# A change to a kernel

A Trainium2 kernel in raw Bass. Each change is traced through the code before it is run; then its result is given, and at the end why.

## The inputs

From the reference program:

~~~python
D_MODEL = 1024
BATCH = 1
SEQ = 256
DEPTH = 2
CHUNK = 64
EPS = 1e-6
N_BRANCHES = 2
D_CONV = D_MODEL
CONV_KERNEL = 31
D_POOL = D_MODEL
POOL_WINDOWS = (2, 4, 8, 16)
N_POOL_GROUPS = len(POOL_WINDOWS)
POOL_GROUP = D_POOL // N_POOL_GROUPS
D_IN = 2 * D_CONV + D_POOL + N_BRANCHES * D_MODEL
N_MOD = 6
PEER_HEADS = 8
PEER_NKEYS = 128
PEER_EXPERTS = PEER_NKEYS * PEER_NKEYS
PEER_DKEY = 256
PEER_DHALF = PEER_DKEY // 2
PEER_TOPK = 16
PEER_BLOCK = 128
kernel_name = "hybrid_gated_conv_pool_peer_encoder"
_drawn_inputs = setup_inputs
def setup_inputs(seed: int = 0) -> dict:
    key = jax.random.key(seed)
    ks = jax.random.split(key, 24)
    f32 = jnp.float32
    L, D = DEPTH, D_MODEL
    nrm = lambda k, shape, s: jax.random.normal(k, shape, f32) * s
    return {
        "x": nrm(ks[0], (BATCH, SEQ, D), 1.0),
        "c": nrm(ks[1], (BATCH, D), 1.0),
        "ada_w": nrm(ks[2], (L, D, N_MOD * D), 0.5 * D ** -0.5),
        "ada_b": nrm(ks[3], (L, N_MOD * D), 0.02),
        "norm1_g": 1.0 + nrm(ks[4], (L, D), 0.05),
        "w_in": nrm(ks[5], (L, D, D_IN), D ** -0.5),
        "b_in": nrm(ks[6], (L, D_IN), 0.02),
        "conv_w": nrm(ks[7], (L, CONV_KERNEL, D_CONV), CONV_KERNEL ** -0.5),
        "conv_b": nrm(ks[8], (L, D_CONV), 0.02),
        "conv_ln_g": 1.0 + nrm(ks[9], (L, D_CONV), 0.05),
        "conv_ln_b": nrm(ks[10], (L, D_CONV), 0.02),
        "w_conv_out": nrm(ks[11], (L, D_CONV, D), D_CONV ** -0.5),
        "pool_w": nrm(ks[12], (L, N_POOL_GROUPS, POOL_GROUP, POOL_GROUP), POOL_GROUP ** -0.5),
        "pool_scale": 0.5 + nrm(ks[13], (L, D_POOL), 0.1),
        "w_out": nrm(ks[14], (L, D, D), D ** -0.5),
        "b_out": nrm(ks[15], (L, D), 0.02),
        "norm2_g": 1.0 + nrm(ks[16], (L, D), 0.05),
        "peer_wq": nrm(ks[17], (L, D, PEER_HEADS * PEER_DKEY), D ** -0.5),
        "peer_keys": nrm(ks[18], (L, PEER_HEADS, 2, PEER_NKEYS, PEER_DHALF), PEER_DHALF ** -0.5),
        "peer_u": nrm(ks[19], (L, PEER_EXPERTS, D), D ** -0.5),
        "peer_v": nrm(ks[20], (L, PEER_EXPERTS, D), 1.0),
        "final_g": 1.0 + nrm(ks[21], (D,), 0.05),
    }
def setup_inputs(seed=0):
    import zlib
    import numpy as np
    out = dict(_drawn_inputs(seed))
    spreads = {}
    factors = {'b_in': 3.423, 'conv_b': 2.781, 'conv_ln_b': 3.377}
    for name, (base, spread) in spreads.items():
        noise = np.random.default_rng([zlib.crc32(name.encode()), seed]).standard_normal(out[name].shape)
        drawn = base * np.exp(spread * noise) if base else spread * noise
        out[name] = __import__('jax').numpy.asarray(drawn.astype(out[name].dtype))
    for name, factor in factors.items():
        out[name] = (out[name] * factor).astype(out[name].dtype)
    return out
~~~

## The kernel

This version passes the check below. Parts that the changes do not touch are left out, as marked.

~~~python
import numpy as np
import concourse.bass as bass
from concourse import mybir
from concourse.alu_op_type import AluOpType as ALU
from contextlib import ExitStack
F32 = mybir.dt.float32
F32R = mybir.dt.float32r
U32 = mybir.dt.uint32
ACT = mybir.ActivationFunctionType
AX = mybir.AxisListType
P = 128
D = 1024
T = 256
DEPTH = 2
KD = D // P
KP = 3
KV = KD - KP
TT = T // P
TAPS = 31
PADC = TAPS - 1
WINDOWS = (2, 4, 8, 16)
PADP = 16
HEADS = 8
HP = 2 * HEADS
NKEYS = 128
TOPK = 16
CHUNKS = NKEYS
EPS = 1e-6
NEG = -3.0e38
SLOTS = 4
SLOT = 2048
SEC = 1024
NB = SEC // SLOTS
CPS = 2
CSEC = SLOTS * CPS
USECS = CHUNKS // CSEC
N_ADA, N_IN = 6, 5
S_ADA01 = 0
S_X = 2
S_CO = 10
S_OUT = 11
S_Y = 12
S_Q1 = 14
S_U = 15
S_V = S_U + USECS
N_SEC = S_V + USECS
W_IN, W_CO, W_OUT, W_Q, N_W = 0, 16, 24, 32, 48
X_SECTIONS = ((("in", 0), ("in", 1), ("ada", 8), ("ada", 9)),
              (("in", 2), ("in", 3), ("in", 4), ("in", 5)),
              (("ada", 10), ("ada", 11), ("in", 6), ("in", 7)),
              (("in", 8), ("in", 9), ("ada", 12), ("ada", 13)),
              (("in", 10), ("in", 11), ("in", 12), ("in", 13)),
              (("ada", 14), ("ada", 15), ("in", 14), ("in", 15)),
              (("in", 16), ("in", 17), ("ada", 16), ("ada", 17)),
              (("in", 18), ("in", 19), ("ada", 18), ("ada", 19)))
X_PLACE = {block: (S_X + i, s) for i, slots in enumerate(X_SECTIONS) for s, block in enumerate(slots)}
def place(n):
    if n < W_CO:
        return X_PLACE["in", n // 2]
    if n < W_Q:
        return (S_CO if n < W_OUT else S_OUT), n % 8 // 2
    if n < W_Q + KD:
        return S_Y + (n - W_Q) // 4, n % 4 // 2
    return S_Q1, n % 8 // 2
V_N1, V_BIN, V_CB, V_LG, V_LB, V_PS, V_BO, V_N2 = 0, 8, 48, 56, 64, 72, 80, 88
ROWS_A = 96
V_ADAB, V_C, V_FG = ROWS_A, ROWS_A + 48, ROWS_A + 56
ROWS_B = 64
NVEC = ROWS_A + ROWS_B
M_SH1, M_SC1, M_G1, M_SH2, M_SC2, M_G2 = (KD * i for i in range(6))
TG = 4
NTG = T // TG
TB = 8
TV = 2
def build(nc, x, c, ada_w, ada_b, norm1_g, w_in, b_in, conv_w, conv_b, conv_ln_g, conv_ln_b, w_conv_out,
          pool_w, pool_scale, w_out, b_out, norm2_g, peer_wq, peer_keys, peer_u, peer_v, final_g, out):
    ctx = ExitStack()
    with ctx:
        def sb(name, shape, dt=F32, stack=ctx):
            return stack.enter_context(nc.sbuf_tensor(name, shape, dt))
        def sem(name):
            return ctx.enter_context(nc.semaphore(name))
        ring = sb("ring", [P, SLOTS, SLOT])
# ... lines 84 to 99 left out
        ps = ctx.enter_context(nc.psum_tensor("ps", [P, 8, 512], F32))
        def tile(j):
            return ps[:, j % 4, 0:T]
        def co_tile(j):
            return ps[:, 4 + j % 2, 0:T]
        def pair(j):
            return ps[:, j // 2, (j % 2) * T:(j % 2 + 1) * T]
        def weight_tile(s, j):
            return ring[:, s, :].rearrange("p (k n) -> p k n", k=KD)[:, :, (j % 2) * P:(j % 2 + 1) * P]
        def by_group(v):
            return v.rearrange("p (k n) -> p k n", k=KD)
# ... lines 111 to 116 left out
        u_pad = sb("u_pad", [P, KD, PADC + T], stack=mix)
# ... lines 118 to 125 left out
        gate_a, gate_b, q_t = gates_q[:, 0:KD, :], gates_q[:, KD:2 * KD, :], gates_q
        pool_out = sb("pool_out", [P, KD, T], stack=mix)
        val_y = sb("val_y", [P, KD, T], stack=mix)
        keys_n = scaled[:, :, :].rearrange("p k (a n) -> p (k a) n", a=2)
        xn = val_y
        tap_p = scaled[:, 0:2 * KP, :].rearrange("p (b k) t -> p b k t", b=2)
        ada_acc = pool_out[:, :, :].rearrange("p (b k) t -> p b (k t)", b=2)
        ada_acc5 = u_pad[:, :, :].rearrange("p k t -> p (k t)")[:, 0:SEC]
        pw = sb("pw", [P, KD, 2 * P], stack=mix)
        cw_n = sb("cw_n", [124, 2, P], stack=mix)
        cw = sb("cw", [P, 2 * 124], stack=mix)
        root = sb("root", [P, T], stack=mix)
        rs = sb("rs", [P, T], stack=mix)
        rows = sb("rows", [P, 2 * DEPTH, P], stack=mix)
# ... lines 140 to 142 left out
        part = ExitStack()
        h_hi = sb("h_hi", [P, KD, T], F32R, stack=part)
        h_lo = sb("h_lo", [P, KD, T], F32R, stack=part)
        part.close()
# ... lines 147 to 151 left out
        R0 = 96 * T
        def tail(at, n, dt=F32):
            v = gs[:, R0 + at:R0 + at + n]
            return v if dt is F32 else v.bitcast(dt)
# ... lines 156 to 192 left out
        ada_part = sem("ada_part")
        ada_mm = sem("ada_mm")
# ... lines 195 to 204 left out
        y_out = sem("y_out")
# ... lines 206 to 219 left out
        pool_mm = sem("pool_mm")
        pool_ready = sem("pool_ready")
# ... lines 222 to 251 left out
        def kview(w):
            return w.rearrange("l (k p) n -> l p k n", p=P)
        ada_v, in_v, co_v, wo_v, wq_v = (kview(w) for w in (ada_w, w_in, w_conv_out, w_out, peer_wq))
# ... lines 255 to 258 left out
        def slot_done(eng, s, l, section, i=0):
            eng.wait_ge(slot_read[s], (l * N_SEC + i) + (section + 2))
        passed = sem("passed")
        def wait_alone(eng, semaphore, value):
            eng.wait_ge(semaphore, value)
            eng.sem_inc(passed, 1)
        block = ctx.enter_context(nc.Block())
        @block.sync
        def _(sp):
            sp.dma_start(val_y[:, :, :].rearrange("p (a k) t -> p a (k t)", a=TT),
                         x[0].rearrange("(a p) d -> p a d", p=P)).then_inc(x_in, 16)
            def load(l, first, i, s, dst, src):
                sp.wait_ge(slot_read[s], (l * N_SEC + i) + (first + 1))
                sp.dma_start(dst, src).then_inc(ring_full[s], 16)
            def stream(l, first, count, source):
                with sp.Fori(0, count) as i:
                    for s in range(SLOTS):
                        load(l, first, i, s, *source(i, s))
            def columns(l, w):
                return lambda i, s: (ring[:, s, :].rearrange("p (k n) -> p k n", k=KD),
                                     w[l, :, :, bass.ds(i * SEC + s * NB, NB)])
            def experts(l, w):
                return lambda i, s: (ring[:, s, :].rearrange("p (c d) -> p c d", c=CPS),
                                     w[l, :, bass.ds(i * CSEC + s * CPS, CPS), :])
            with sp.Fori(0, DEPTH) as l:
                def mixed(first, count, w, sixth):
                    with sp.Fori(0, count) as i:
                        for s in range(SLOTS):
                            src, at = (w, 0) if s < 2 else (ada_v, sixth * SEC)
                            load(l, first, i, s, ring[:, s, :].rearrange("p (k n) -> p k n", k=KD),
                                 src[l, :, :, bass.ds(i * (2 * NB) + (at + s % 2 * NB), NB)])
                def plain(first, w, section):
                    for s in range(SLOTS):
                        load(l, first, 0, s, *columns(l, w)(section, s))
                stream(l, S_ADA01, 2, columns(l, ada_v))
                for i, slots in enumerate(X_SECTIONS):
                    for s, (which, b) in enumerate(slots):
                        w = in_v if which == "in" else ada_v
                        load(l, S_X + i, 0, s, ring[:, s, :].rearrange("p (k n) -> p k n", k=KD),
                             w[l, :, :, b * NB:(b + 1) * NB])
                plain(S_CO, co_v, 0)
                plain(S_OUT, wo_v, 0)
                mixed(S_Y, 2, wq_v, 5)
                plain(S_Q1, wq_v, 1)
                stream(l, S_U, USECS, experts(l, u_v))
                stream(l, S_V, USECS, experts(l, v_v))
            sp.wait_ge(fin_ready, 2)
            sp.dma_start(out[0].rearrange("(a p) d -> p a d", p=P), o_sb).then_inc(out_done, 16)
            sp.wait_ge(out_done, 16)
        @block.gpsimd
        def _(pool):
            pool.memset(ident[:, :], 0.0)
# ... lines 311 to 320 left out
            with pool.Fori(0, DEPTH) as l:
# ... lines 322 to 333 left out
                pool.drain()
                def window(dst, src, g, lo, shift):
                    k = 2 * g
                    end = PADP + T
                    pool.tensor_tensor(dst[:, k:KD, lo:end], src[:, k:KD, lo:end],
                                       src[:, k:KD, lo - shift:end - shift], ALU.add)
                    pool.drain()
# ... lines 341 to 363 left out
                def away_rows(i, n):
                    pool.wait_ge(hot2_ready, (l * NTG + i * TB) + (n + 1))
                    pool.tensor_tensor(
                        away[:, n % 2, :, :], iota[:, :].unsqueeze(1).broadcast_to([P, TG, P]),
                        idx_t[:, 2, bass.ds(i * (TB * TG) + n * TG, TG)].unsqueeze(2).broadcast_to([P, TG, P]),
                        ALU.subtract).then_inc(away_ready, 1)
                def weight_turn(i, last=False):
                    for n in range(TB):
                        if not (last and n == TB - 1):
                            away_rows(i, n + 1)
                        pool.wait_ge(hot1_eq, (l * NTG + i * TB) + (n + 1))
                        pool.tensor_tensor(
                            hot1[:, n % 2, TV:TG, :], hot1[:, n % 2, TV:TG, :],
                            idx_t[:, 1, bass.ds(i * (TB * TG) + n * TG + TV, TG - TV)].unsqueeze(2).broadcast_to(
                                [P, TG - TV, P]), ALU.mult).then_inc(hot1_weighted, 1)
# ... lines 379 to 383 left out
        def _(act):
            for l in range(DEPTH):
                at = 0
                for w, n in ((norm1_g, 8), (b_in, 40), (conv_b, 8), (conv_ln_g, 8), (conv_ln_b, 8),
                             (pool_scale, 8), (b_out, 8), (norm2_g, 8)):
                    act.dma_start(rows[at:at + n, 2 * l, :], w[l].rearrange("(r p) -> r p", p=P)).then_inc(rows_in, 16)
                    at += n
                act.dma_start(rows[0:48, 2 * l + 1, :], ada_b[l].rearrange("(r p) -> r p", p=P)).then_inc(rows_in, 16)
# ... lines 392 to 399 left out
            def norm_root(l, n, per):
                act.activation(sq[:, :, :], x_t[:, :, :], ACT.Square).then_inc(sq_ready, 1)
                act.wait_ge(mean_mm, l * per + n)
                act.activation(root[:, :], ps[:, 6, 0:T], ACT.Sqrt, bias=eps[:, 0:1]).then_inc(root_ready, 1)
# ... lines 404 to 416 left out
            def square(l, j):
                act.wait_ge(x_sum, l * KD + (j + 1))
                act.activation(sq[:, j, :], x_t[:, j, :], ACT.Square).then_inc(sq2_ready, 1)
            def round_w(l, n):
                section, s = place(n)
                if n % 2 == 0:
                    act.wait_ge(ring_full[s], l * (N_SEC * 16) + (section + 1) * 16)
                act.wait_ge(part_mm, l * N_W + (n + 1))
                act.activation(by_group(st_hi[:, n % 2, :]), weight_tile(s, n), ACT.Copy).then_inc(w_hi, 1)
            with act.Fori(0, DEPTH) as l:
                act.wait_ge(x_ready, l + 1)
                for i in range(2):
                    act.dma_start(cw_n[:, i, :], cw_v[l, 124 * i:124 * i + 124, :]).then_inc(small_in, 16)
                for i in range(2):
                    act.dma_start(keys_n[:, KD * i:KD * (i + 1), :],
                                  keys_v[l, :, KD * i:KD * (i + 1), :]).then_inc(small_in, 16)
                act.dma_start(pw[:, :, :], pw_v[l]).then_inc(small_in, 16)
                norm_root(l, 1, 3)
                act.wait_ge(mod_ready, l * 3 + 1)
                act.wait_ge(xn_ready, l + 1)
                for k in range(KD):
                    act.activation(h_hi[:, k, :], xn[:, k, :], ACT.Identity, bias=mod[:, M_SH1 + k:M_SH1 + k + 1],
                                   scale=amp[:, 0, k:k + 1]).then_inc(h_hi_ready, 1)
                round_w(l, 0)
                act.wait_ge(h_ready, l * KD + KD)
                for i, (dst, func) in enumerate(((val_y, ACT.Identity), (sq, ACT.Sigmoid), (p_pad, ACT.Identity),
                                                 (gate_a, ACT.Sigmoid), (gate_b, ACT.Sigmoid))):
                    for j in range(KD):
                        n = i * KD + j
                        if n < W_CO:
                            if n + 1 < W_CO:
                                round_w(l, n + 1)
                            act.wait_ge(part_mm, l * N_W + (n + 3))
                        elif j % 2 == 0:
                            section, s = X_PLACE["in", n // 2]
                            slot_done(act, s, l, section)
                        o = dst[:, j, PADP:PADP + T] if i == 2 else dst[:, j, :]
                        act.activation(o, tile(j), func,
                                       bias=lv[:, V_BIN + n:V_BIN + n + 1]).then_inc(z_out, 1)
                        if n >= W_CO:
                            for tap in (2 * (n - W_CO), 2 * (n - W_CO) + 1):
                                tap_product(l, tap)
                for k in range(KD):
# ... lines 460 to 468 left out
                for n in range(W_CO + 1, W_OUT + 1):
                    round_w(l, n)
                act.wait_ge(mod_ready, l * 3 + 2)
                for j in range(KD):
                    if j + 1 < KD:
                        round_w(l, W_OUT + j + 1)
                    act.wait_ge(part_mm, l * N_W + (W_OUT + j + 3))
                    act.activation(scaled[:, j, :], tile(j), ACT.Identity, bias=g1b[:, j:j + 1],
                                   scale=mod[:, M_G1 + j:M_G1 + j + 1]).then_inc(res_ready, 1)
                    if j:
                        square(l, j - 1)
                square(l, KD - 1)
                act.wait_ge(mean_mm, l * 3 + 3)
                act.activation(root[:, :], ps[:, 6, 0:T], ACT.Sqrt, bias=eps[:, 0:1]).then_inc(root_ready, 1)
                for k in range(KD):
                    act.wait_ge(scaled_ready, l * (2 * KD) + (KD + k + 1))
                    act.activation(h_hi[:, k, :], scaled[:, k, :], ACT.Identity,
                                   bias=mod[:, M_SH2 + k:M_SH2 + k + 1]).then_inc(h_hi_ready, 1)
                round_w(l, W_Q)
                for j in range(HP):
                    if j + 1 < HP:
                        round_w(l, W_Q + j + 1)
                    act.wait_ge(part_mm, l * N_W + (W_Q + j + 3))
                    act.activation(q_t[:, j, :], tile(j), ACT.Copy).then_inc(q_out, 1)
                act.wait_ge(score_mm, l * TT + 2)
                act.activation(scores[:, HP * P:2 * HP * P].rearrange("p (b n) -> p b n", n=512),
                               ps[:, 4:8, :], ACT.Copy).then_inc(score_a, 1)
                def round_u(sec, n):
                    sec, n = sec + n // CSEC, n % CSEC
                    cc, b = sec * CSEC + n, n % 2
                    if b == 0:
                        act.wait_ge(ut_mm, (l * (CHUNKS // 2) + sec * (CSEC // 2)) + (n // 2 + 1))
                    else:
                        slot_done(act, n // CPS, l, S_U, sec)
                    act.wait_ge(s_mm, (l * CHUNKS + cc) + 1)
                    act.activation(st_hi[:, b, :].rearrange("p (a n) -> p a n", a=2),
                                   ps[:, 2 * b:2 * b + 2, :], ACT.Copy).then_inc(ut_hi, 1)
                def gelu(cc, b):
                    act.wait_ge(s_mm, (l * CHUNKS + cc) + 3)
                    act.activation(gs[:, bass.ds(cc * T, T)], ps[:, 4 + b, 0:T], ACT.Gelu).then_inc(s_act, 1)
                def u_section(i, last=False):
                    for n in range(CSEC):
                        if not (last and n == CSEC - 1):
                            round_u(i, n + 1)
                        gelu(i * CSEC + n, n % 2)
# ... lines 514 to 547 left out
        def _(dve):
# ... lines 549 to 557 left out
            def norm_scale(l, n, gain):
                dve.wait_ge(root_ready, n)
                dve.reciprocal(rs[:, :], root[:, :])
                dve.drain()
                for k in range(KD):
                    dve.scalar_tensor_tensor(scaled[:, k, :], x_t[:, k, :], gain(k), rs[:, :], ALU.mult,
                                             ALU.mult).then_inc(scaled_ready, 1)
            wait_alone(dve, c_ready, 1)
            with dve.Fori(0, DEPTH) as l:
                dve.wait_ge(x_ready, l + 1)
                dve.tensor_copy(lv[:, :], vecs[:, bass.ds(l * NVEC, NVEC)])
                dve.memset(u_pad[:, :, 0:PADC], 0.0)
                def ada_steps(section, s, dst, ks=range(KD)):
                    o = dst.rearrange("p (s n) -> p s n", s=2)
                    for k in ks:
                        w = ring[:, s:s + 2, k * NB:(k + 1) * NB]
                        if k == 0:
                            dve.wait_ge(ring_full[s], l * (N_SEC * 16) + (section + 1) * 16)
                            dve.wait_ge(ring_full[s + 1], l * (N_SEC * 16) + (section + 1) * 16)
                            last = dve.tensor_scalar(o, w, c_act[:, 0:1], None, ALU.mult)
                        else:
                            dve.drain()
                            last = dve.scalar_tensor_tensor(o, w, c_act[:, k:k + 1], o, ALU.mult, ALU.add)
                        if k == KD - 1:
                            last.then_inc(slot_read[s], 1)
                            dve.drain().then_inc(slot_read[s + 1], 1)
                            dve.drain().then_inc(ada_part, 1)
                def ada_half(a, q):
                    acc = ada_acc5 if a == 5 else ada_acc[:, a % 2, :]
                    return acc[:, q * 2 * NB:(q + 1) * 2 * NB]
                def ada_between(n, at, section, s, dst):
                    if at <= n < at + 4:
                        ada_steps(section, s, dst, (2 * (n - at), 2 * (n - at) + 1))
                def rest_w(n):
                    section, s = place(n)
                    dve.wait_ge(w_hi, l * N_W + (n + 1))
                    dve.tensor_tensor(by_group(st_lo[:, n % 2, :]), weight_tile(s, n),
                                      by_group(st_hi[:, n % 2, :]).bitcast(F32),
                                      ALU.subtract).then_inc(slot_read[s] if n % 2 else w_lo, 1)
                def take_mod(a0, a1):
                    dve.wait_ge(ada_mm, l * (2 * N_ADA) + 2 * a1)
                    dve.tensor_tensor(mod[:, a0 * KD:a1 * KD], ps[:, 7, a0 * KD:a1 * KD],
                                      lv[:, V_ADAB + a0 * KD:V_ADAB + a1 * KD], ALU.add)
                    dve.drain()
                ada_steps(S_ADA01, 0, ada_half(0, 0))
                ada_steps(S_ADA01, 2, ada_half(0, 1))
                ada_steps(S_ADA01 + 1, 0, ada_half(1, 0))
                dve.wait_ge(root_ready, l * 3 + 1)
                dve.reciprocal(rs[:, :], root[:, :]).then_inc(rs_ready, 1)
                ada_steps(S_ADA01 + 1, 2, ada_half(1, 1))
                dve.wait_ge(setup_mm, l + 1)
                dve.tensor_copy(cw[:, :], ps[:, 4, 0:2 * 124])
                dve.tensor_copy(keys_t[:, :, :].rearrange("p (b c) n -> p b (c n)", c=4), ps[:, 0:4, :]).then_inc(setup_ready, 1)
                take_mod(0, 2)
                dve.scalar_tensor_tensor(amp[:, 0, :], mod[:, M_SC1:M_SC1 + KD], 1.0, lv[:, V_N1:V_N1 + KD], ALU.add,
                                         ALU.mult).then_inc(mod_ready, 1)
                dve.drain()
                dve.wait_ge(xn_ready, l + 1)
                for k in range(KD):
                    dve.tensor_scalar(h[:, k, :], xn[:, k, :], amp[:, 0, k:k + 1],
                                      mod[:, M_SH1 + k:M_SH1 + k + 1], ALU.mult, ALU.add).then_inc(h_ready, 1)
                dve.drain()
                for k in range(KD):
                    dve.wait_ge(h_hi_ready, l * (2 * KD) + (k + 1))
                    last = dve.tensor_tensor(h_lo[:, k, :], h[:, k, :], h_hi[:, k, :].bitcast(F32), ALU.subtract)
                last.then_inc(x_lo_ready, 1)
                for n in range(W_CO):
                    rest_w(n)
                    ada_between(n, 1, *X_PLACE["ada", 8], ada_half(2, 0))
                    ada_between(n, 9, *X_PLACE["ada", 10], ada_half(2, 1))
                for j in range(KD):
                    dve.wait_ge(z_out, l * (N_IN * KD) + (4 + KD + j + 1))
                    dve.tensor_tensor(u_pad[:, j, PADC:PADC + T], val_y[:, j, :], sq[:, j, :], ALU.mult).then_inc(glu_ready, 1)
                dve.drain()
                for k in range(KV):
                    dve.tensor_scalar(conv[:, k, :], u_pad[:, k, 0:T], cw[:, k:k + 1],
                                      lv[:, V_CB + k:V_CB + k + 1], ALU.mult, ALU.add)
                for first, end, a, q in ((1, 6, 3, 0), (6, 14, 3, 1), (14, 22, 4, 0), (22, 28, 4, 1),
                                         (28, TAPS - 1, None, None)):
                    with dve.Fori(first, end) as tap:
                        dve.drain()
                        for k in range(KV):
                            dve.scalar_tensor_tensor(conv[:, k, :], u_pad[:, k, bass.ds(tap, T)],
                                                     cw[:, bass.ds(tap * KD + k, 1)], conv[:, k, :], ALU.mult, ALU.add)
                    if a:
                        if (a, q) == (4, 0):
                            dve.wait_ge(ada_mm, l * (2 * N_ADA) + 6)
                        ada_steps(*X_PLACE["ada", 4 * a + 2 * q], ada_half(a, q))
                dve.drain()
                for k in range(KV):
                    dve.scalar_tensor_tensor(conv[:, k, :], u_pad[:, k, TAPS - 1:TAPS - 1 + T],
                                             cw[:, (TAPS - 1) * KD + k:(TAPS - 1) * KD + k + 1], conv[:, k, :],
                                             ALU.mult, ALU.add).then_inc(conv_ready, 1)
                dve.wait_ge(cen_mm, l + 1)
                for k in range(KD):
                    dve.tensor_tensor(conv[:, k, :], conv[:, k, :], ps[:, 5, 0:T], ALU.subtract).then_inc(cen_ready, 1)
                dve.wait_ge(root_ready, l * 3 + 2)
                dve.reciprocal(rs[:, :], root[:, :])
                dve.drain()
                for k in range(KD):
                    dve.tensor_tensor(scaled[:, k, :], conv[:, k, :], rs[:, :], ALU.mult).then_inc(scaled_ready, 1)
                rest_w(W_CO)
                for k in range(KD):
                    dve.wait_ge(conv_act, l * KD + (k + 1))
                    dve.tensor_copy(h_hi[:, k, :], conv[:, k, :]).then_inc(x_hi_ready, 1)
                dve.drain()
                dve.tensor_tensor(h_lo[:, :, :], conv[:, :, :], h_hi[:, :, :].bitcast(F32), ALU.subtract).then_inc(x_lo_ready, 1)
                for j in range(KD):
                    if j % 2 == 0:
# ... lines 667 to 670 left out
                for j in range(KD):
                    if j + 1 < KD:
                        rest_w(W_CO + j + 1)
                    dve.wait_ge(part_mm, l * N_W + (W_CO + j + 3))
                    dve.tensor_tensor(val_y[:, j, :], co_tile(j), gate_a[:, j, :], ALU.mult).then_inc(y_out, 1)
                    dve.drain()
                    dve.tensor_tensor(val_y[:, j, :], val_y[:, j, :], pool_out[:, j, :], ALU.add)
                    dve.drain()
                    dve.tensor_copy(y_hi[:, j, :], val_y[:, j, :]).then_inc(x_hi_ready, 1)
                    dve.drain()
                    last = dve.tensor_tensor(y_lo[:, j, :], val_y[:, j, :], y_hi[:, j, :].bitcast(F32), ALU.subtract)
                last.then_inc(x_lo_ready, 1)
                rest_w(W_OUT)
                take_mod(2, 5)
                dve.tensor_tensor(g1b[:, :], mod[:, M_G1:M_G1 + KD], lv[:, V_BO:V_BO + KD], ALU.mult)
                dve.scalar_tensor_tensor(amp[:, 1, :], mod[:, M_SC2:M_SC2 + KD], 1.0, lv[:, V_N2:V_N2 + KD],
                                         ALU.add, ALU.mult).then_inc(mod_ready, 1)
                for j in range(KD):
                    if j + 1 < KD:
                        rest_w(W_OUT + j + 1)
                    dve.wait_ge(res_ready, l * KD + (j + 1))
                    dve.tensor_tensor(x_t[:, j, :], x_t[:, j, :], scaled[:, j, :], ALU.add).then_inc(x_sum, 1)
                norm_scale(l, l * 3 + 3, lambda k: amp[:, 1, k:k + 1])
                for k in range(KD):
                    dve.wait_ge(h_hi_ready, l * (2 * KD) + (KD + k + 1))
                    last = dve.scalar_tensor_tensor(h_lo[:, k, :], scaled[:, k, :], mod[:, M_SH2 + k:M_SH2 + k + 1],
                                                    h_hi[:, k, :].bitcast(F32), ALU.add, ALU.subtract)
                last.then_inc(x_lo_ready, 1)
                for n in range(HP):
                    rest_w(W_Q + n)
                    ada_between(n, 2, S_Y, 2, ada_half(5, 0))
                    ada_between(n, 6, S_Y + 1, 2, ada_half(5, 1))
                take_mod(5, 6)
                dve.drain().then_inc(mod_ready, 1)
                dve.wait_ge(score_mm, l * TT + 1)
                dve.tensor_copy(scores[:, 0:HP * P].rearrange("p (b n) -> p b n", n=512), ps[:, 0:4, :]).then_inc(score_v, 1)
                wait_alone(dve, score_a, l + 1)
                def rest_u(cc, b):
                    dve.wait_ge(ut_hi, (l * CHUNKS + cc) + 3)
                    dve.tensor_tensor(st_lo[:, b, :].rearrange("p (a n) -> p a n", a=2), ps[:, 2 * b:2 * b + 2, :],
                                      st_hi[:, b, :].bitcast(F32).rearrange("p (a n) -> p a n", a=2),
                                      ALU.subtract).then_inc(ut_lo, 1)
                def top16(values, spare, n_idx):
                    dve.max(best_v[:, 0:8], values)
                    dve.drain()
                    dve.match_replace(out=spare, in_to_replace=best_v[:, 0:8], in_values=values, imm_value=NEG)
                    dve.max_index(n_idx[:, 0:8], best_v[:, 0:8], values)
                    dve.drain()
                    dve.max(best_v[:, 8:16], spare)
                    dve.drain()
                    dve.max_index(n_idx[:, 8:16], best_v[:, 8:16], spare)
                    dve.drain()
# ... lines 723 to 783 left out
                with dve.Fori(12, USECS) as i:
                    for n in range(CSEC):
                        rest_u(i * CSEC + n, n % 2)
                def own_rows(first, n):
                    dve.drain()
                    dve.tensor_copy(own[:, :, 0:n], idx_t[:, 0:2, bass.ds(first, n)])
                    dve.drain()
                def hot_rows(n):
                    dve.tensor_tensor(
                        hot1[:, n % 2, TV:TG, :], iota[:, :].unsqueeze(1).broadcast_to([P, TG - TV, P]),
                        own[:, 0, n * TG + TV:(n + 1) * TG].unsqueeze(2).broadcast_to([P, TG - TV, P]),
                        ALU.is_equal).then_inc(hot1_eq, 1)
                    for k in range(TV):
                        t = n * TG + k
                        last = dve.tensor_scalar(hot1[:, n % 2, k, :], iota[:, :], own[:, 0, t:t + 1],
                                                 own[:, 1, t:t + 1], ALU.is_equal, ALU.mult)
                    last.then_inc(hot1_ready, 1)
                def weigh(g, b):
                    dve.wait_ge(w_mm, (l * NTG + g) + 3)
                    acts = gs[:, :].rearrange("p (c t) -> p t c", t=T)[:, bass.ds(g * TG, TG), :]
                    dve.tensor_tensor(acts, acts, ps[:, b, :].rearrange("p (t c) -> p t c", t=TG),
                                      ALU.mult).then_inc(w_used, 1)
# ... lines 806 to 841 left out
        def _(pe):
# ... lines 843 to 855 left out
            xin = val_y[:, :, :].rearrange("p (a k) t -> p a (k t)", a=TT)
            def to_channels(src):
                for k in range(KD):
                    for a in range(TT):
                        last = pe.transpose(ps[:, 4 + k // 2, (k % 2) * T + a * P:(k % 2) * T + (a + 1) * P],
                                            src[:, a, k * P:(k + 1) * P], ident[:, :])
                return last
            to_channels(xin).then_inc(start_mm, 1)
            pe.wait_ge(c_ready, 1)
            def mean_of(src, bank, before=lambda k: None, first=0):
                for k in range(KD):
                    before(k)
                    last = pe.matmul(ps[:, bank, 0:T], mean_w[:, :], src[:, (first + k) % KD, :], start=(k == 0),
                                     stop=(k == KD - 1))
                return last
            def ada_sum(l, a):
                acc = ada_acc5 if a == 5 else ada_acc[:, a % 2, :]
                for q in range(2):
                    pe.wait_ge(ada_part, l * (2 * N_ADA) + (2 * a + q + 1))
                    for j in range(q * KD // 2, (q + 1) * KD // 2):
                        last = pe.matmul(ps[:, 7, a * KD + j:a * KD + j + 1], acc[:, j * P:(j + 1) * P], ones[:, 0:1],
                                         start=True, stop=True)
                    last.then_inc(ada_mm, 1)
            def split_tile(l, n, before=None, x_hi=h_hi, x_lo=h_lo, out=None, hi_ready=None):
                b, (section, s) = n % 2, place(n)
                out = tile(n) if out is None else out
                pe.wait_ge(w_hi, l * N_W + (n + 1))
                if before:
                    before()
                for k in range(KD):
                    if n in (0, W_CO, W_OUT, W_Q):
                        hi_ready(k)
                    pe.matmul(out, st_hi[:, b, k * P:(k + 1) * P], x_hi[:, k, :], start=(k == 0), stop=False)
                if b:
                    slot_done(pe, s, l, section)
                else:
                    pe.wait_ge(w_lo, l * (N_W // 2) + (n // 2 + 1))
                for k in range(KD):
                    pe.matmul(out, st_lo[:, b, k * P:(k + 1) * P], x_hi[:, k, :], start=False, stop=False)
                pe.wait_ge(x_lo_ready, l * 4 + (1 if n < W_CO else 2 if n < W_OUT else 3 if n < W_Q else 4))
                for k in range(KD):
                    last = pe.matmul(out, st_hi[:, b, k * P:(k + 1) * P], x_lo[:, k, :], start=False,
                                     stop=(k == KD - 1))
                last.then_inc(part_mm, 1)
            with pe.Fori(0, DEPTH) as l:
                pe.wait_ge(sq_ready, l + 1)
                mean_of(sq, 6).then_inc(mean_mm, 1)
                pe.wait_ge(small_in, l * (5 * 16) + 5 * 16)
                for j in range(HP):
                    pe.transpose(ps[:, j // 4, (j % 4) * P:(j % 4 + 1) * P], keys_n[:, j, :], ident[:, :])
                for i in range(2):
# ... lines 907 to 911 left out
                for n in range(W_CO):
                    split_tile(l, n, lambda: pe.wait_ge(z_out, l * (N_IN * KD) + (n + 1)),
                               hi_ready=lambda k: pe.wait_ge(h_hi_ready, l * (2 * KD) + (k + 1)))
                ada_sum(l, 2)
                pe.wait_ge(h_ready, l * KD + KD)
                for n in range(W_CO, N_IN * KD):
                    section, s = X_PLACE["in", n // 2]
                    if n % 2 == 0:
                        pe.wait_ge(ring_full[s], l * (N_SEC * 16) + (section + 1) * 16)
                    pe.wait_ge(z_out, l * (N_IN * KD) + (n + 1))
                    for k in range(KD):
                        at = k * NB + n % 2 * P
                        last = pe.matmul(tile(n), ring[:, s, at:at + P], h[:, k, :], start=(k == 0), stop=(k == KD - 1))
                    if n % 2:
                        last.then_inc(slot_read[s], 1)
                pe.wait_ge(tap_added, l * (TAPS - 1) + (TAPS - 1))
                mean_of(conv, 5, lambda k: k < KP or pe.wait_ge(conv_ready, l * KV + (k - KP + 1)), KV).then_inc(cen_mm, 1)
                ada_sum(l, 3)
                mean_of(sq, 6, lambda k: pe.wait_ge(sqc_ready, l * KD + (k + 1))).then_inc(mean_mm, 1)
                ada_sum(l, 4)
                pe.wait_ge(pooled_ready, l + 1)
                pe.wait_ge(z_out, l * (N_IN * KD) + (N_IN * KD + 4))
                for j in range(KD):
                    g, half = j // 2, j % 2
                    for k in range(2):
                        last = pe.matmul(pair(j),
                                         pw[:, 2 * g + k, half * P:(half + 1) * P],
                                         (win_a, win_b)[g % 2][:, 2 * g + k, PADP:PADP + T],
                                         start=(k == 0), stop=(k == 1))
                    if half:
                        last.then_inc(pool_mm, 1)
                def bank_of(sem_, n, banks):
                    return (lambda: pe.wait_ge(sem_, l * KD + (n % KD - banks + 1))) if n % KD >= banks else None
                for n in range(W_CO, W_OUT):
                    split_tile(l, n, bank_of(y_out, n, 2), out=co_tile(n),
                               hi_ready=lambda k: pe.wait_ge(x_hi_ready, l * (2 * KD) + (k + 1)))
                pe.wait_ge(pool_ready, l * KD + KD)
                for n in range(W_OUT, W_Q):
                    split_tile(l, n, bank_of(res_ready, n, 4), y_hi, y_lo,
                               hi_ready=lambda k: pe.wait_ge(x_hi_ready, l * (2 * KD) + (KD + k + 1)))
                pe.wait_ge(sum_ready, l + 1)
                pe.matmul(ps[:, 6, 0:T], mean_w[:, :], sq[:, 0, :], start=True, stop=True).then_inc(mean_mm, 1)
                for n in range(HP):
                    split_tile(l, W_Q + n, (lambda: pe.wait_ge(q_out, l * HP + (n - 3))) if n >= 4 else None,
                               hi_ready=lambda k: pe.wait_ge(h_hi_ready, l * (2 * KD) + (KD + k + 1)))
                pe.wait_ge(mod_ready, l * 3 + 2)
                ada_sum(l, 5)
                pe.wait_ge(q_out, l * HP + HP)
                pe.wait_ge(mod_ready, l * 3 + 3)
                for a in range(TT):
# ... lines 962 to 967 left out
                def turn_u(sec, n):
                    sec, n = sec + n // CSEC, n % CSEC
                    cc, b, s = sec * CSEC + n, n % 2, n // CPS
                    if n % CPS == 0:
                        pe.wait_ge(ring_full[s], (l * N_SEC + sec) * 16 + (S_U + 1) * 16)
                    pe.wait_ge(ut_hi, (l * CHUNKS + cc) + 1)
                    pe.wait_ge(ut_lo, (l * CHUNKS + cc) + 1)
                    for k in range(KD):
                        last = pe.transpose(ps[:, 2 * b + k // 4, (k % 4) * P:(k % 4 + 1) * P],
                                            ring[:, s, b * D + k * P:b * D + (k + 1) * P], ident[:, :])
                    last.then_inc(slot_read[s] if b == CPS - 1 else ut_mm, 1)
                def use_u(sec, n):
                    cc, b = sec * CSEC + n, n % 2
                    o = ps[:, 4 + b, 0:T]
                    pe.wait_ge(s_act, (l * CHUNKS + cc) + 1)
                    pe.wait_ge(ut_hi, (l * CHUNKS + cc) + 3)
                    for k in range(KD):
                        pe.matmul(o, st_hi[:, b, k * P:(k + 1) * P], h_hi[:, k, :], start=(k == 0), stop=False)
                        pe.matmul(o, st_hi[:, b, k * P:(k + 1) * P], h_lo[:, k, :], start=False, stop=False)
                    pe.wait_ge(ut_lo, (l * CHUNKS + cc) + 3)
                    for k in range(KD):
                        last = pe.matmul(o, st_lo[:, b, k * P:(k + 1) * P], h_hi[:, k, :], start=False, stop=(k == KD - 1))
                    last.then_inc(s_mm, 1)
                def u_section(i, last=False):
                    for n in range(CSEC):
                        if not (last and n == CSEC - 1):
                            turn_u(i, n + 1)
                        use_u(i, n)
# ... lines 996 to 1018 left out
                pe.wait_ge(w_used, l * NTG + (NTG + 2))
                def v_section(i, first=False, final=False):
                    for n in range(CSEC):
                        b = n % 2
# ... lines 1023 to 1052 left out
_INS = ["x", "c", "ada_w", "ada_b", "norm1_g", "w_in", "b_in", "conv_w", "conv_b", "conv_ln_g", "conv_ln_b",
        "w_conv_out", "pool_w", "pool_scale", "w_out", "b_out", "norm2_g", "peer_wq", "peer_keys", "peer_u",
        "peer_v", "final_g"]
def kernel(**inputs):
# ... lines 1057 to 1060 left out
    for name in _INS:
        a = np.ascontiguousarray(inputs[name])
        arrays[f"in_{name}"] = a
        args.append(nc.dram_tensor(f"in_{name}", a.shape, mybir.dt.from_np(a.dtype), kind="ExternalInput").ap())
    args.append(nc.dram_tensor("out_x", (1, T, D), F32, kind="ExternalOutput").ap())
# ... lines 1066 to 1069 left out
~~~

## The check

Each version is built for the chip and then run in the instruction-level simulator with its race detector on. The run must end, and the outputs must be finite and agree with the reference within bounds. A version can fail by a data race, a semaphore race, a deadlock, NaN or inf, wrong values, a read of memory that it has not written, or a refusal by the build. The simulator fills memory that was never written with NaN and refuses most reads of bytes that still belong to an earlier tile.

## Change 1, to the kernel above

~~~diff
--- before.py
+++ after.py
@@ -53,6 +53,9 @@
               (("ada", 14), ("ada", 15), ("in", 14), ("in", 15)),
               (("in", 16), ("in", 17), ("ada", 16), ("ada", 17)),
               (("in", 18), ("in", 19), ("ada", 18), ("ada", 19)))
+Y_SECTIONS = ((("ada", 20), ("ada", 21), ("q", 0), ("q", 1)),
+              (("q", 2), ("q", 3), ("ada", 22), ("ada", 23)))
+Y_PLACE = {block: (S_Y + i, s) for i, slots in enumerate(Y_SECTIONS) for s, block in enumerate(slots)}
 X_PLACE = {block: (S_X + i, s) for i, slots in enumerate(X_SECTIONS) for s, block in enumerate(slots)}
 def place(n):
     if n < W_CO:
@@ -60,7 +63,7 @@
     if n < W_Q:
         return (S_CO if n < W_OUT else S_OUT), n % 8 // 2
     if n < W_Q + KD:
-        return S_Y + (n - W_Q) // 4, n % 4 // 2
+        return Y_PLACE["q", (n - W_Q) // 2]
     return S_Q1, n % 8 // 2
 V_N1, V_BIN, V_CB, V_LG, V_LB, V_PS, V_BO, V_N2 = 0, 8, 48, 56, 64, 72, 80, 88
 ROWS_A = 96
@@ -281,12 +284,6 @@
                 return lambda i, s: (ring[:, s, :].rearrange("p (c d) -> p c d", c=CPS),
                                      w[l, :, bass.ds(i * CSEC + s * CPS, CPS), :])
             with sp.Fori(0, DEPTH) as l:
-                def mixed(first, count, w, sixth):
-                    with sp.Fori(0, count) as i:
-                        for s in range(SLOTS):
-                            src, at = (w, 0) if s < 2 else (ada_v, sixth * SEC)
-                            load(l, first, i, s, ring[:, s, :].rearrange("p (k n) -> p k n", k=KD),
-                                 src[l, :, :, bass.ds(i * (2 * NB) + (at + s % 2 * NB), NB)])
                 def plain(first, w, section):
                     for s in range(SLOTS):
                         load(l, first, 0, s, *columns(l, w)(section, s))
@@ -298,7 +295,11 @@
                              w[l, :, :, b * NB:(b + 1) * NB])
                 plain(S_CO, co_v, 0)
                 plain(S_OUT, wo_v, 0)
-                mixed(S_Y, 2, wq_v, 5)
+                for i, slots in enumerate(Y_SECTIONS):
+                    for s, (which, b) in enumerate(slots):
+                        w = wq_v if which == "q" else ada_v
+                        load(l, S_Y + i, 0, s, ring[:, s, :].rearrange("p (k n) -> p k n", k=KD),
+                             w[l, :, :, b * NB:(b + 1) * NB])
                 plain(S_Q1, wq_v, 1)
                 stream(l, S_U, USECS, experts(l, u_v))
                 stream(l, S_V, USECS, experts(l, v_v))
@@ -432,19 +433,20 @@
                                   keys_v[l, :, KD * i:KD * (i + 1), :]).then_inc(small_in, 16)
                 act.dma_start(pw[:, :, :], pw_v[l]).then_inc(small_in, 16)
                 norm_root(l, 1, 3)
+                round_w(l, 0)
+                round_w(l, 1)
                 act.wait_ge(mod_ready, l * 3 + 1)
                 act.wait_ge(xn_ready, l + 1)
                 for k in range(KD):
                     act.activation(h_hi[:, k, :], xn[:, k, :], ACT.Identity, bias=mod[:, M_SH1 + k:M_SH1 + k + 1],
                                    scale=amp[:, 0, k:k + 1]).then_inc(h_hi_ready, 1)
-                round_w(l, 0)
                 act.wait_ge(h_ready, l * KD + KD)
                 for i, (dst, func) in enumerate(((val_y, ACT.Identity), (sq, ACT.Sigmoid), (p_pad, ACT.Identity),
                                                  (gate_a, ACT.Sigmoid), (gate_b, ACT.Sigmoid))):
                     for j in range(KD):
                         n = i * KD + j
                         if n < W_CO:
-                            if n + 1 < W_CO:
+                            if 0 < n < W_CO - 1:
                                 round_w(l, n + 1)
                             act.wait_ge(part_mm, l * N_W + (n + 3))
                         elif j % 2 == 0:
@@ -478,15 +480,16 @@
                     if j:
                         square(l, j - 1)
                 square(l, KD - 1)
+                round_w(l, W_Q)
+                round_w(l, W_Q + 1)
                 act.wait_ge(mean_mm, l * 3 + 3)
                 act.activation(root[:, :], ps[:, 6, 0:T], ACT.Sqrt, bias=eps[:, 0:1]).then_inc(root_ready, 1)
                 for k in range(KD):
                     act.wait_ge(scaled_ready, l * (2 * KD) + (KD + k + 1))
                     act.activation(h_hi[:, k, :], scaled[:, k, :], ACT.Identity,
                                    bias=mod[:, M_SH2 + k:M_SH2 + k + 1]).then_inc(h_hi_ready, 1)
-                round_w(l, W_Q)
                 for j in range(HP):
-                    if j + 1 < HP:
+                    if 0 < j < HP - 1:
                         round_w(l, W_Q + j + 1)
                     act.wait_ge(part_mm, l * N_W + (W_Q + j + 3))
                     act.activation(q_t[:, j, :], tile(j), ACT.Copy).then_inc(q_out, 1)
@@ -612,6 +615,7 @@
                 dve.scalar_tensor_tensor(amp[:, 0, :], mod[:, M_SC1:M_SC1 + KD], 1.0, lv[:, V_N1:V_N1 + KD], ALU.add,
                                          ALU.mult).then_inc(mod_ready, 1)
                 dve.drain()
+                rest_w(0)
                 dve.wait_ge(xn_ready, l + 1)
                 for k in range(KD):
                     dve.tensor_scalar(h[:, k, :], xn[:, k, :], amp[:, 0, k:k + 1],
@@ -622,7 +626,8 @@
                     last = dve.tensor_tensor(h_lo[:, k, :], h[:, k, :], h_hi[:, k, :].bitcast(F32), ALU.subtract)
                 last.then_inc(x_lo_ready, 1)
                 for n in range(W_CO):
-                    rest_w(n)
+                    if n:
+                        rest_w(n)
                     ada_between(n, 1, *X_PLACE["ada", 8], ada_half(2, 0))
                     ada_between(n, 9, *X_PLACE["ada", 10], ada_half(2, 1))
                 for j in range(KD):
@@ -642,15 +647,17 @@
                     if a:
                         if (a, q) == (4, 0):
                             dve.wait_ge(ada_mm, l * (2 * N_ADA) + 6)
-                        ada_steps(*X_PLACE["ada", 4 * a + 2 * q], ada_half(a, q))
+                        ada_steps(*X_PLACE["ada", 4 * a + 2 * q], ada_half(a, q), range(3 if (a, q) == (4, 1) else KD))
                 dve.drain()
                 for k in range(KV):
                     dve.scalar_tensor_tensor(conv[:, k, :], u_pad[:, k, TAPS - 1:TAPS - 1 + T],
                                              cw[:, (TAPS - 1) * KD + k:(TAPS - 1) * KD + k + 1], conv[:, k, :],
                                              ALU.mult, ALU.add).then_inc(conv_ready, 1)
+                ada_steps(*X_PLACE["ada", 18], ada_half(4, 1), (3, 4))
                 dve.wait_ge(cen_mm, l + 1)
                 for k in range(KD):
                     dve.tensor_tensor(conv[:, k, :], conv[:, k, :], ps[:, 5, 0:T], ALU.subtract).then_inc(cen_ready, 1)
+                ada_steps(*X_PLACE["ada", 18], ada_half(4, 1), (5, 6, 7))
                 dve.wait_ge(root_ready, l * 3 + 2)
                 dve.reciprocal(rs[:, :], root[:, :])
                 dve.drain()
@@ -690,6 +697,8 @@
                         rest_w(W_OUT + j + 1)
                     dve.wait_ge(res_ready, l * KD + (j + 1))
                     dve.tensor_tensor(x_t[:, j, :], x_t[:, j, :], scaled[:, j, :], ALU.add).then_inc(x_sum, 1)
+                ada_steps(*Y_PLACE["ada", 20], ada_half(5, 0))
+                rest_w(W_Q)
                 norm_scale(l, l * 3 + 3, lambda k: amp[:, 1, k:k + 1])
                 for k in range(KD):
                     dve.wait_ge(h_hi_ready, l * (2 * KD) + (KD + k + 1))
@@ -697,9 +706,9 @@
                                                     h_hi[:, k, :].bitcast(F32), ALU.add, ALU.subtract)
                 last.then_inc(x_lo_ready, 1)
                 for n in range(HP):
-                    rest_w(W_Q + n)
-                    ada_between(n, 2, S_Y, 2, ada_half(5, 0))
-                    ada_between(n, 6, S_Y + 1, 2, ada_half(5, 1))
+                    if n:
+                        rest_w(W_Q + n)
+                    ada_between(n, 6, *Y_PLACE["ada", 22], ada_half(5, 1))
                 take_mod(5, 6)
                 dve.drain().then_inc(mod_ready, 1)
                 dve.wait_ge(score_mm, l * TT + 1)
@@ -876,7 +885,7 @@
                         last = pe.matmul(ps[:, 7, a * KD + j:a * KD + j + 1], acc[:, j * P:(j + 1) * P], ones[:, 0:1],
                                          start=True, stop=True)
                     last.then_inc(ada_mm, 1)
-            def split_tile(l, n, before=None, x_hi=h_hi, x_lo=h_lo, out=None, hi_ready=None):
+            def split_tile(l, n, before=None, x_hi=h_hi, x_lo=h_lo, out=None, hi_ready=None, between=lambda: None):
                 b, (section, s) = n % 2, place(n)
                 out = tile(n) if out is None else out
                 pe.wait_ge(w_hi, l * N_W + (n + 1))
@@ -892,6 +901,7 @@
                     pe.wait_ge(w_lo, l * (N_W // 2) + (n // 2 + 1))
                 for k in range(KD):
                     pe.matmul(out, st_lo[:, b, k * P:(k + 1) * P], x_hi[:, k, :], start=False, stop=False)
+                between()
                 pe.wait_ge(x_lo_ready, l * 4 + (1 if n < W_CO else 2 if n < W_OUT else 3 if n < W_Q else 4))
                 for k in range(KD):
                     last = pe.matmul(out, st_hi[:, b, k * P:(k + 1) * P], x_lo[:, k, :], start=False,
@@ -928,7 +938,6 @@
                 mean_of(conv, 5, lambda k: k < KP or pe.wait_ge(conv_ready, l * KV + (k - KP + 1)), KV).then_inc(cen_mm, 1)
                 ada_sum(l, 3)
                 mean_of(sq, 6, lambda k: pe.wait_ge(sqc_ready, l * KD + (k + 1))).then_inc(mean_mm, 1)
-                ada_sum(l, 4)
                 pe.wait_ge(pooled_ready, l + 1)
                 pe.wait_ge(z_out, l * (N_IN * KD) + (N_IN * KD + 4))
                 for j in range(KD):
@@ -943,7 +952,7 @@
                 def bank_of(sem_, n, banks):
                     return (lambda: pe.wait_ge(sem_, l * KD + (n % KD - banks + 1))) if n % KD >= banks else None
                 for n in range(W_CO, W_OUT):
-                    split_tile(l, n, bank_of(y_out, n, 2), out=co_tile(n),
+                    split_tile(l, n, bank_of(y_out, n, 2), out=co_tile(n), between=lambda: n == W_CO and ada_sum(l, 4),
                                hi_ready=lambda k: pe.wait_ge(x_hi_ready, l * (2 * KD) + (k + 1)))
                 pe.wait_ge(pool_ready, l * KD + KD)
                 for n in range(W_OUT, W_Q):
~~~

### Trace

1. The diff, hunk by hunk.
- `Y_SECTIONS`/`Y_PLACE`: in section S_Y (12) slots 0,1 hold ada 20,21 and slots 2,3 hold q 0,1; in section 13 slots 0,1 hold q 2,3 and slots 2,3 hold ada 22,23. `place` and the sync loads follow; `mixed` goes.
- ACT: `round_w` of 0 and 1 moves ahead of the `mod_ready`/`xn_ready` waits; `round_w` of 32 and 33 moves ahead of `mean_mm`. Touches st_hi, w_hi, part_mm.
- DVE: `rest_w(0)` and `rest_w(W_Q)` move earlier (st_lo, w_lo).
- DVE: `ada_steps` for (4,1) is cut into k 0-2, 3-4 and 5-7 (ada_acc half 0, slots 2,3, ada_part).
- DVE: `ada_half(5, 0)` is done whole before `norm_scale`; `ada_half(5, 1)` stays in the Q loop at n=6.
- PE: `ada_sum(l, 4)` leaves its place before the pool matmuls and goes inside `split_tile(W_CO)` through `between`.

2. Ring placement. n=32,33 give q 0 = (12,2); n=34,35 give (12,3); n=36,37 give (13,0); n=38,39 give (13,1). The old ada column was 5*1024 = 5120, which is block 20 of 256, so the new loads fetch the same columns. Each slot of sections 12 and 13 still receives one `slot_read` increment: slots 0,1 of section 12 from `ada_steps` at k=7, slots 2,3 from `rest_w` of 33 and 35; slots 0,1 of section 13 from `rest_w` of 37 and 39, slots 2,3 from `ada_steps` at n=9. The counts agree.

3. Can the loads deadlock? The sync queue issues section 13 slot 2 after `rest_w(33)` and slot 3 after `rest_w(35)` (Q iterations 1 and 3). `ada_between(n, 6, ...)` first needs them at iteration 6. S_Q1 slot 0 needs `rest_w(37)`, iteration 5, and is used at iteration 8. S_Q1 slot 2 needs the ada half finished at iteration 9, and is used by n=44, iteration 12. No cycle.

4. Early `round_w(l, 0)` and `(l, 1)`. `part_mm` must be l*48+1 and l*48+2. Since tile n is awaited as n+3, an offset of 2 stands, so both need only the previous layer's tiles. `ring_full` at section 2 slot 0 needs the slot's ada reads in sections 0 and 1. DVE does `ada_steps(S_ADA01 + 1, 0, ...)` before its `root_ready` wait, and ACT gives `root_ready` before `round_w`. In layer 1, could st_hi still be read by the U-phase matmuls? `norm_root` waits on `mean_mm`, whose matmul follows those on PE; the Trainium skill's TensorE page states that matmuls complete in program order. DVE's last `rest_u` is awaited by PE through `ut_lo` before that. Those printed readers are ordered.

5. ACT loop bounds: with `0 < n < W_CO - 1`, n=0 rounds nothing, n=1 rounds 2, n=14 rounds 15, n=15 nothing. Every tile is rounded once. For Q, j=1 rounds 34 and j=14 rounds 47. `round_w(33)` needs `part_mm` 34, tile 31, already awaited at j=7 of the output loop.

6. Early `rest_w`. `rest_w(0)` waits `w_hi` l*48+1, which ACT now gives without `mod_ready`; DVE has already issued `mod_ready` anyway. Its write of st_lo[0] follows tile n-2 through `round_w`'s `part_mm` wait. For `rest_w(W_Q)`, `w_hi` 33 follows tile 30. w_lo counts even n once each: `if n:` drops the repeat. ACT's `root_ready` does not depend on either, so no cycle closes.

7. `ada_half(5, 0)` earlier: it writes the first 512 columns of `u_pad` flattened (row 286 per k, so k 0 and 1). The DVE conv over k 0-4 read these earlier on the same queue, with drains between. If another name shares those bytes, such as y_hi, PE's reads ended before `res_ready` reached KD, which DVE awaited in the loop above. In the printed lines this closes.

8. The split of (4,1): k=0 still waits on both `ring_full` semaphores, and k=3 and k=5 begin with `dve.drain()`. The increments come at k=7, after `cen_ready`. PE needs cen_mm first, and `ada_sum(l, 3)` waits `ada_part` l*12+8, produced before the (4,0) half. S_CO slots 2,3 load later, but before `rest_w(W_CO + 4)`. No hang follows.

9. The move of `ada_sum(l, 4)`. It reads `ada_acc[:, 0, :]`, declared as `ada_acc = pool_out[:, :, :].rearrange("p (b k) t -> p b (k t)", b=2)`; half 0 is pool_out channels 0-3. Who writes pool_out next, and after what? Before the change PE ran `ada_sum(l, 4)`, then the pool matmuls with `last.then_inc(pool_mm, 1)`. Anything waiting on `pool_mm` was therefore behind the ada reads in PE order.

Now the order on PE is: pool matmuls and `pool_mm`, then `split_tile(l, 16)`: eight st_hi matmuls, eight st_lo matmuls, `between()` with eight ada_sum matmuls, then the `x_lo_ready` wait. The pool_mm signal no longer covers the reads.

10. The DVE side: it rounds h_hi with `x_hi_ready`, computes h_lo with `.then_inc(x_lo_ready, 1)`, then runs `for j in range(KD): if j % 2 == 0:` whose body is left out. The next printed loop adds `pool_out[:, j, :]` into val_y, so the pooled value is written before it. GpSimd has no PSUM access, so the pool matmul results in `pair(j)` must come out through DVE or ACT, and the loop stepping by pairs matches one `pool_mm` increment per two j. The write itself is unseen; a wait on `ada_mm` there cannot be excluded, but the old order needed none.

11. Could another semaphore order them? PE's last wait before `between()` is `w_lo` for tile 16 and the `x_hi_ready` counts, which order DVE before PE, not the reverse. The first printed DVE wait that follows ada_sum on PE is `part_mm` for tile 16 (`W_CO + j + 3`), and that stands after the pool loop. So writes to pool_out channel 0 can run from the moment h_lo is issued, while PE may still read the same bytes as weights. PE's `x_lo_ready` wait does not help either: it orders DVE before PE, not the reverse. It is an unordered SBUF read against a write; if lost, modulation 4 (scale 2) would be summed from pooled values.

12. PSUM around `between`: tile 16 is accumulating in bank 4 while ada_sum writes bank 7 columns 32-39 with start=True. The Trainium skill's PSUM page confines the clearing to one bank and the written quadrants, so the open group is untouched. `n == W_CO` is evaluated during the same trip, so one ada_sum occurs; `ada_mm` still reaches l*12+10 before `take_mod(2, 5)`.

13. Weighing: ring, counts and bounds hold. The one fault found is pool_out being rewritten after `pool_mm` while `ada_sum(l, 4)` reads its alias later on PE. It needs no rare value, only absence of an `ada_mm` wait in the left-out body. A data race is the likeliest first failure; a pass would rest on such an unseen wait.

Verdict before the run: it fails with a data race (chance of passing: 14 in 100).

### Result

The version failed with a data race.

~~~text
RaceCondition: Single-core race (core 0)
READ(pool_out) without proper synchronization with prior op WRITE(pool_out) which is DVE instruction #315, but this READ is only synchronized with DVE instructions through #313.
Prior Instruction I-3248 : DVE TensorScalarPtr wait:S[pool_mm]>=R[DVE_tmp_3245] out=[dt.float32@pool_out_set:[[2048, 128], [1, 256]]] in=[dt.float32@ps_set:[[4096, 128], [1, 256]], dt.float32@lv_set+72:[[160, 128], [1, 1]], dt.float32@gates_q_set+2048:[[4096, 128], [1, 256]]] op0=AluOpType.mult reverse0=False op1=AluOpType.mult reverse1=False apply_transpose=False is_tensor_scalar_addr=False is_scalar_tensor_tensor=True is_tensor_tensor_scan=False negate_second_output=False  update:S[pool_ready]++1
Current Instruction I-5709 :  PE Matmult wait:S[ada_part]>=R[PE_tmp_5706] out=[dt.float32@ps_set+3616:[[4096, 128], [1, 1]]] in=[dt.float32@ones_set:[[1, 128], [1, 1]], dt.float32@pool_out_set:[[2048, 128], [1, 128]]] start_tensor_calc=True stop_tensor_calc=True tile_size=(128, 128) tile_position=(0, 0) 
~~~

## Trying a fix

Steps 9 to 11 found this fault: PE's I-5709, whose output +3616 is bank 7 column 32, reads pool_out for `ada_sum(l, 4)`, unordered with DVE's I-3248, released by `pool_mm`. DVE must wait for all ten `ada_mm` increments before its pool loop; PE's move can stay.

~~~diff
--- before.py
+++ after.py
@@ -670,4 +670,5 @@
                 dve.drain()
                 dve.tensor_tensor(h_lo[:, :, :], conv[:, :, :], h_hi[:, :, :].bitcast(F32), ALU.subtract).then_inc(x_lo_ready, 1)
+                dve.wait_ge(ada_mm, l * (2 * N_ADA) + 10)
                 for j in range(KD):
                     if j % 2 == 0:
~~~

Five sums give ten `ada_mm` increments per layer, so the wait covers both halves of `ada_sum(l, 4)` before any pool_out write. PE reaches them with `rest_w(W_CO)`, the `x_hi_ready` copies and all ten `ada_part` increments already issued by DVE, so no cycle should close. Later increments follow on PE in order. The remaining risk is a second fault among the early roundings or in a left-out alias; the printed orders there hold, so a pass is likely. Chance of passing: 88 in 100.

The patched version passed the check.

The pass confirms that the `ada_mm` wait at l*12+10 puts the sums' reads before DVE's pool writes and closes no cycle; the patched version was not run on a chip. "Ten `ada_mm` increments per layer" is a miscount: a layer has six sums and twelve increments, and the first five sums bring the count to l*12+10. The patch cures the fault and keeps every hunk of the change. It gives up the overlap of DVE's pool loop with tile 16's first sixteen matmuls and the sums. "DVE must wait" is too strong: `ada_sum(l, 4)` put back before `pool_mm` would also order them, at the cost of that move.

## Why change 1 failed

A semaphore raised by PE covers only the PE reads that precede the raise. In the passing kernel `ada_sum(l, 4)` stood before the pool matmuls, and TensorE completes matmuls in program order, so `pool_mm` protected its reads too. A chip is harmed as well: the Trainium skill calls unsynchronised access by independent engines a real hazard, and here the partial sums can be replaced by pooled values (not run).

The trace in hindsight. The verdict before the run was right. Steps 9 to 11 decided it. Step 10 rested on a left-out body; the message settles that the pool write waits on `pool_mm` and is not ordered after the sums' reads. One slip is in step 8, "PE needs cen_mm first": `mean_of(conv, 5, ...)` on PE gives `cen_mm`, and DVE waits for it. The recounted numbers hold: `part_mm` 34 for `round_w(33)` (tile 31 plus 3), row width 286, block 20, `ada_mm` l*12+10, bank 7 columns 32-39. The failing message does not settle whether y_hi shares bytes with u_pad, as step 7 allowed; the patched version passed with that code unchanged.

To carry over. When a read of an aliased buffer is moved later on an engine, check whether the semaphore that releases the buffer's next writer is raised before or after the read's new place in that engine's order. If it is raised before, something else must order the writer after the read.
